# A change to a kernel

A Trainium2 kernel in Tile. Each change is traced through the code before it is run; then its result is given, and at the end why.

## The inputs

From the reference program:

~~~python
D_MODEL = 4096
BATCH = 1
SEQ = 256
DEPTH = 1
MIX_WIDTH = D_MODEL
ML_HEADS = 8
ML_DV = MIX_WIDTH // 2 // ML_HEADS
ML_DQK = ML_DV // 2
ML_WIDTH = ML_HEADS * ML_DV
ML_QK_WIDTH = ML_HEADS * ML_DQK
ML_CHUNK = 64
ML_CONV = 4
NSA_HEADS = 16
NSA_HD = (MIX_WIDTH - ML_WIDTH) // NSA_HEADS
NSA_GROUPS = 4
NSA_HPG = NSA_HEADS // NSA_GROUPS
NSA_WIDTH = NSA_HEADS * NSA_HD
NSA_KV_WIDTH = NSA_GROUPS * NSA_HD
CMP_STRIDE = 16
CMP_LEN = 2 * CMP_STRIDE
CMP_HIDDEN = 2 * NSA_HD
SEL_LEN = 64
SEL_TOPK = 16
SEL_QBLOCK = 64
WIN = 512
WIN_QBLOCK = 128
N_BRANCH = 3
REL_BUCKETS = 32
REL_MAX_DIST = 128
PLE_DIM = 256
EPS = 1e-6
NEG_INF = -1e30
FORCE_SCORE = 1e4
IN_SPLITS = (ML_QK_WIDTH, ML_QK_WIDTH, ML_WIDTH, ML_WIDTH, ML_WIDTH, ML_HEADS, ML_HEADS,
             NSA_WIDTH, NSA_KV_WIDTH, NSA_KV_WIDTH, NSA_KV_WIDTH, NSA_KV_WIDTH,
             NSA_KV_WIDTH, NSA_KV_WIDTH, NSA_HEADS * N_BRANCH, NSA_WIDTH)
IN_WIDTH = sum(IN_SPLITS)
_drawn_inputs = setup_inputs
def setup_inputs(seed: int = 0) -> dict:
    key = jax.random.key(seed)
    ks = jax.random.split(key, 20)
    L = DEPTH
    def nrm(k, shape, s):
        return s * jax.random.normal(k, shape, jnp.float32)
    return {
        'x': nrm(ks[0], (BATCH, SEQ, D_MODEL), 1.0),
        'p': nrm(ks[1], (DEPTH, BATCH, SEQ, PLE_DIM), 1.0),
        'norm_w': 1.0 + nrm(ks[2], (L, D_MODEL), 0.05),
        'w_in': nrm(ks[3], (L, D_MODEL, IN_WIDTH), D_MODEL ** -0.5),
        'ml_conv_w': nrm(ks[4], (L, ML_CONV, 2 * ML_QK_WIDTH), ML_CONV ** -0.5),
        'ml_i_bias': nrm(ks[5], (L, ML_HEADS), 0.1),
        'ml_f_bias': 3.0 + nrm(ks[6], (L, ML_HEADS), 0.5),
        'ml_head_norm_w': 1.0 + nrm(ks[7], (L, ML_HEADS, ML_DV), 0.05),
        'nsa_q_norm_w': 1.0 + nrm(ks[8], (L, NSA_HD), 0.05),
        'nsa_k_norm_w': 1.0 + nrm(ks[9], (L, N_BRANCH, NSA_HD), 0.05),
        'cmp_pe_k': nrm(ks[10], (L, CMP_LEN, NSA_HD), 0.1),
        'cmp_pe_v': nrm(ks[11], (L, CMP_LEN, NSA_HD), 0.1),
        'cmp_k_w1': nrm(ks[12], (L, CMP_LEN * NSA_HD, CMP_HIDDEN), (CMP_LEN * NSA_HD) ** -0.5),
        'cmp_k_w2': nrm(ks[13], (L, CMP_HIDDEN, NSA_HD), CMP_HIDDEN ** -0.5),
        'cmp_v_w1': nrm(ks[14], (L, CMP_LEN * NSA_HD, CMP_HIDDEN), (CMP_LEN * NSA_HD) ** -0.5),
        'cmp_v_w2': nrm(ks[15], (L, CMP_HIDDEN, NSA_HD), CMP_HIDDEN ** -0.5),
        'rel_bias': nrm(ks[16], (REL_BUCKETS, NSA_HEADS), 0.5),
        'w_out': nrm(ks[17], (L, MIX_WIDTH, D_MODEL), MIX_WIDTH ** -0.5),
        'ple_proj': nrm(ks[18], (L, PLE_DIM, D_MODEL), PLE_DIM ** -0.5),
        'ple_gate': nrm(ks[19], (L, D_MODEL, D_MODEL), D_MODEL ** -0.5),
    }
def setup_inputs(seed=0):
    import zlib
    import numpy as np
    out = dict(_drawn_inputs(seed))
    spreads = {}
    factors = {'ml_i_bias': 64.0,
     'ml_head_norm_w': 5.669,
     'nsa_q_norm_w': 8.0,
     'nsa_k_norm_w': 8.0,
     'cmp_pe_k': 8.0,
     'cmp_pe_v': 5.381,
     'rel_bias': 6.063}
    for name, (base, spread) in spreads.items():
        noise = np.random.default_rng([zlib.crc32(name.encode()), seed]).standard_normal(out[name].shape)
        drawn = base * np.exp(spread * noise) if base else spread * noise
        out[name] = __import__('jax').numpy.asarray(drawn.astype(out[name].dtype))
    for name, factor in factors.items():
        out[name] = (out[name] * factor).astype(out[name].dtype)
    return out
~~~

## The kernel

This version passes the check below.

~~~python
from collections import deque
from contextlib import ExitStack
import numpy as np
import concourse.bass as bass
import concourse.tile as tile
from concourse import mybir
from concourse._compat import with_exitstack
from concourse.masks import make_identity
F32 = mybir.dt.float32
F32R = mybir.dt.float32r
AF = mybir.ActivationFunctionType
OP = mybir.AluOpType
AX = mybir.AxisListType
S = 256
D = 4096
EPS = 1e-6
NEG = -1e30
NCMP = 15
HD = 128
COLS = {"kc": 10256, "vc": 10768, "ks": 11280, "vs": 11792, "kw": 12304, "vw": 12816}
COLS.update({f"nz{i}": 13376 + 512 * i for i in range(4)})
COLS.update({f"nq{i}": 8208 + 512 * i for i in range(4)})
COLS.update({f"mq{i}": 512 * i for i in range(2)})
COLS.update({f"mk{i}": 1024 + 512 * i for i in range(2)})
COLS.update({f"mv{i}": 2048 + 512 * i for i in range(4)})
COLS.update({f"mo{i}": 4096 + 512 * i for i in range(4)})
COLS.update({f"mz{i}": 6144 + 512 * i for i in range(4)})
ORDER = ["kc", "vc", "small", "ks", "kw", "vs", "vw",
         "nz0", "nq0", "nz1", "mz0", "nq1", "nz2", "mz1", "nq2", "nz3", "mz2", "nq3", "mz3",
         "mq0", "mk0", "mv0", "mv1", "mq1", "mk1", "mv2", "mv3", "mo0", "mo1", "mo2", "mo3"]
WIDE = [n for n in ORDER if n != "small"]
LOOK = 2
XN = (14, 17, 20, 23)
RAWB = 5
@with_exitstack
def hymba_block(ctx: ExitStack, tc: tile.TileContext, a, out: bass.AP):
    nc = tc.nc
    MM = nc.tensor.matmul
    cp = ctx.enter_context(tc.tile_pool(name="consts", bufs=1))
    wk = ctx.enter_context(tc.tile_pool(name="work", bufs=1))
    psp = ctx.enter_context(tc.tile_pool(name="psum", bufs=1, space=bass.MemoryType.PSUM))
    drp = ctx.enter_context(tc.tile_pool(name="dram", bufs=1, space=bass.MemoryType.DRAM))
    ctx.enter_context(tc.manual_schedule())
    def side(i, shape):
        return psp.tile(shape, F32, tag=f"sd{i}", name=f"sd{i}")
    def utile(shape):
        return wk.tile(shape, F32, tag="u", name="u", bufs=3)
    def sqtile(shape):
        return wk.tile(shape, F32, tag="sq", name="sq")
    def stile(shape):
        return wk.tile(shape, F32, tag="s", name="s", bufs=3)
    def pttile(shape):
        return wk.tile(shape, F32, tag="pt", name="pt", bufs=2)
    def small(shape, tag, bufs=2):
        return wk.tile(shape, F32, tag=tag, name=tag, bufs=bufs)
    def const(name, shape):
        t = cp.tile(shape, F32, name=name + "_c")
        nc.gpsimd.dma_start(t, a[name])
        return t
    nw = cp.tile([128, 32], F32, name="nw")
    nc.scalar.dma_start(nw, a["nw"])
    warm = utile([128, 512])
    nc.vector.memset(warm, 0.0)
    nc.scalar.activation(warm[:, 0:1], warm[:, 1:2], AF.Copy)
    wps = side(3, [128, 512])
    for _ in range(3):
        MM(wps, warm[:, 128:256], warm, start=True, stop=True)
    idn = cp.tile([128, 128], F32, name="idn")
    make_identity(nc, idn)
    epst = cp.tile([128, 1], F32, name="epst")
    nc.gpsimd.memset(epst, EPS)
    ones = cp.tile([8, 128], F32, name="ones")
    nc.gpsimd.memset(ones, 1.0)
    rel33 = cp.tile([33, 16], F32, name="rel33")
    nc.gpsimd.memset(rel33, NEG)
    nc.gpsimd.dma_start(rel33[0:32, :], a["rel"])
    oh = sqtile([33, 864])
    nc.gpsimd.dma_start(oh, a["onehot"])
    qnw = const("qnw", [128, 1])
    knw = const("knw", [128, 3])
    pe = const("pe", [128, 2, 32])
    gb = const("gbias", [8, 2])
    mask01 = const("mask01", [128, 2, NCMP])
    future = const("future", [128, 128])
    fold = const("fold", [128, 64])
    cwt = const("convw", [128, 16, 4])
    hnw = const("hnw", [128, 16])
    w2 = const("w2", [128, 4, 128])
    rt = cp.tile([128, 2], F32, name="rt")
    cw = cp.tile([128, 3], F32, name="cw")
    biasc = cp.tile([128, 23, 16], F32, name="biasc")
    nc.gpsimd.memset(biasc[:, 15:23], NEG)
    gi = cp.tile([128, 2, 64], F32, name="gi")
    sg = cp.tile([128, 2, 48], F32, name="sg")
    kct = cp.tile([128, 4, NCMP], F32, name="kct")
    vcmp = cp.tile([128, 4, 128], F32, name="vcmp")
    mrow = cp.tile([8, 256], F32, name="mrow")
    gt = cp.tile([128, 3, 8], F32, name="gt")
    em = cp.tile([128, 2, 8], F32, name="em")
    hss = cp.tile([128, 2, 8], F32, name="hss")
    rr = cp.tile([128, 2, 8], F32, name="rr")
    rext_d = drp.tile([16, 128, 384], F32, name="rext_d")
    fifo, urgent = deque(), deque()
    done = set()
    def step():
        for queue in (urgent, fifo):
            while queue:
                try:
                    next(queue[0])
                    return True
                except StopIteration:
                    queue.popleft()
        return False
    def require(flag):
        n = 0
        while flag not in done:
            n += 1
            assert step() and n < 10000, flag
    def rsqrt(dst, src, n):
        nc.scalar.activation(dst, src, AF.Sqrt, scale=1.0 / n, bias=epst[0:dst.shape[0]])
        nc.vector.reciprocal(dst, dst)
    def scaled(dst, ps, t, eng):
        if eng:
            nc.scalar.activation(dst, ps, AF.Copy, scale=rt[:, t:t + 1])
        else:
            nc.vector.tensor_scalar(dst, ps, rt[:, t:t + 1], None, op0=OP.mult)
    nat = [None] * 4
    def t_rms():
        ssq = small([128, 2, 4], "ssq")
        for j in range(4):
            while f"xn{j}" not in done:
                yield
            for t in range(2):
                nc.scalar.activation(nat[j][:, t], nat[j][:, t], AF.Square, accum_out=ssq[:, t, j:j + 1])
                yield
        ss = small([128, 2], "ss")
        nc.vector.tensor_reduce(ss, ssq, axis=AX.X, op=OP.add)
        yield
        rsqrt(rt, ss, D)
        yield
    def t_tables():
        nc.vector.tensor_scalar(cw, knw, qnw[:, 0:1], HD ** -0.5, op0=OP.mult, op1=OP.mult)
        p0 = side(0, [16, 384])
        MM(p0, rel33, oh[:, 0:384], start=True, stop=True)
        p1 = side(1, [128, 15, 16])
        for c in range(15):
            i0 = 384 + 128 - 16 * c - 31 + 255
            MM(p1[:, c, :], oh[:, i0:i0 + 128], rel33, start=True, stop=True)
            if c % 5 == 4:
                yield
        rext = stile([16, 384])
        nc.vector.tensor_copy(rext, p0)
        nc.gpsimd.dma_start(rext_d, rext[:, None, :].to_broadcast([16, 128, 384]))
        nc.vector.tensor_copy(biasc[:, 0:15], p1)
        yield
    def evac_u(ps, flag):
        u = utile([128, 2, 512])
        scaled(u[:, 0], ps[0], 0, True)
        scaled(u[:, 1], ps[1], 1, False)
        done.add(flag)
        return u
    def transposed(u, t):
        p = side(t, [128, 4, 128])
        for i in range(4):
            nc.tensor.transpose(p[:, i, :], u[:, t, i * 128:(i + 1) * 128], idn)
        return p
    held = {}
    def t_c(ps, flag, kv):
        u = evac_u(ps, flag)
        yield
        ct = wk.tile([128, 4, 256], F32, tag="qt", name="ct", bufs=2)
        held[f"c{kv}"] = ct
        pp = [transposed(u, 0), transposed(u, 1)]
        yield
        nc.scalar.activation(ct[:, :, 0:128], pp[0], AF.Copy)
        nc.vector.tensor_copy(ct[:, :, 128:256], pp[1])
        yield
    xq = [None] * 4
    def t_xp():
        for q in range(4):
            raw = utile([128, 8, 120])
            for kv in range(2):
                o = 16 * (q // 2)
                v = held[f"c{kv}"][:, :, o:o + 240].rearrange("p g (b l) -> p g b l", l=16)
                l0 = 8 * (q % 2)
                for g in range(4):
                    nc.vector.tensor_tensor(
                        raw[:, :, kv * 60 + g * 15:kv * 60 + (g + 1) * 15].rearrange("p l b -> p b l"),
                        v[:, g, :, l0:l0 + 8],
                        pe[:, kv, None, 8 * q:8 * q + 8].to_broadcast([128, 15, 8]), op=OP.add)
                yield
            xq[q] = wk.tile([128, 2, 8, 120], F32R, tag=f"nat{q}", name=f"xq{q}")
            nc.scalar.activation(xq[q][:, 0], raw, AF.Copy)
            nc.vector.tensor_sub(xq[q][:, 1], raw, xq[q][:, 0])
            done.add(f"xq{q}")
            yield
    def t_small(ps, flag):
        st = stile([128, 256])
        nc.vector.tensor_copy(st, ps[0][:, 0:256])
        done.add(flag)
        yield
        p = side(0, [128, 2, 64])
        for t in range(2):
            MM(p[:, t, :], st[:, t * 128:(t + 1) * 128], fold, start=True, stop=True)
        yield
        for t in range(2):
            scaled(gi[:, t], p[:, t], t, t == 0)
        yield
        nc.scalar.activation(sg, gi[:, :, 16:64], AF.Sigmoid)
        yield
        p = side(0, [8, 2, 256])
        for t in range(2):
            for k in range(2):
                nc.tensor.transpose(p[:, k, t * 128:(t + 1) * 128], gi[:, t, 8 * k:8 * k + 8], idn)
        yield
        rows = sqtile([8, 4, 256])
        li, xf, na, ft = (rows[:, k] for k in range(4))
        nc.scalar.activation(li, p[:, 0], AF.Identity, bias=gb[:, 0:1])
        nc.scalar.activation(xf, p[:, 1], AF.Identity, bias=gb[:, 1:2])
        nc.vector.scalar_tensor_tensor(na, xf, -1.0, xf, op0=OP.mult, op1=OP.min)
        nc.vector.tensor_scalar_min(xf, xf, 0.0)
        yield
        nc.scalar.activation(na, na, AF.Exp)
        nc.scalar.activation(na, na, AF.Ln, bias=1.0)
        yield
        nc.vector.tensor_sub(xf, xf, na)
        for t in range(2):
            c = slice(t * 128, (t + 1) * 128)
            nc.vector.tensor_tensor_scan(ft[:, c], ones, xf[:, c], 0.0, OP.mult, OP.add)
        yield
        nc.vector.tensor_sub(li, li, ft)
        nc.vector.tensor_tensor_scan(mrow[:, 0:128], li[:, 0:128], li[:, 0:128], 0.0, OP.max, OP.max)
        c0 = small([8, 1], "c0", 1)
        nc.vector.tensor_add(c0, ft[:, 127:128], mrow[:, 127:128])
        nc.vector.tensor_tensor_scan(mrow[:, 128:256], li[:, 128:256], li[:, 128:256], c0, OP.max, OP.max)
        yield
        gx = na[:, 0:128]
        nc.vector.tensor_scalar(gx, li[:, 0:128], ft[:, 127:128], None, op0=OP.add)
        nc.vector.tensor_add(ft, ft, mrow)
        yield
        p = side(1, [128, 5, 8])
        for i, src in enumerate((li[:, 0:128], gx, li[:, 128:256], ft[:, 0:128], ft[:, 128:256])):
            nc.tensor.transpose(p[:, i, :], src, idn[0:8, 0:8])
        yield
        nc.vector.tensor_copy(gt, p[:, 0:3, :])
        nc.scalar.activation(em, p[:, 3:5, :], AF.Exp, scale=-1.0)
        yield
    def normed(u):
        sq = sqtile([128, 8, 128])
        v = u.rearrange("p t (h d) -> p (t h) d", d=128)
        nc.scalar.activation(sq, v, AF.Square)
        yield
        ss = small([128, 8], "ss8")
        nc.vector.tensor_reduce(ss, sq, axis=AX.X, op=OP.add)
        yield
        nc.scalar.activation(ss, ss, AF.Sqrt, scale=1.0 / HD, bias=epst)
        yield
        nc.vector.reciprocal(ss, ss)
        nc.vector.tensor_tensor(v, v, ss[:, :, None].to_broadcast([128, 8, 128]), op=OP.mult)
        yield
    def t_k(ps, flag, br):
        u = evac_u(ps, flag)
        yield
        if br == 0:
            held["kT"] = wk.tile([128, 4, 2, 256], F32, tag="a", name="kT")
        kt = held["kT"]
        yield from normed(u)
        pp = [transposed(u, 0), transposed(u, 1)]
        yield
        nc.scalar.activation(kt[:, :, br, 0:128], pp[0], AF.Copy, scale=cw[:, br + 1:br + 2])
        nc.vector.tensor_scalar(kt[:, :, br, 128:256], pp[1], cw[:, br + 1:br + 2], None, op0=OP.mult)
        yield
    def t_v(ps, flag, br):
        if br == 0:
            held["v"] = wk.tile([128, 2, 2, 512], F32, tag="b", name="vsw")
        for t in range(2):
            scaled(held["v"][:, t, br], ps[t], t, t == 0)
        done.add(flag)
        yield
    def t_cmp(ps):
        hs = pttile([120, 512])
        nc.scalar.activation(hs, ps, AF.Silu)
        hp = sqtile([128, 2, 4, 128])
        nc.gpsimd.memset(hp, 0.0)
        yield
        p = side(0, [128, 4, 120])
        for c in range(4):
            nc.tensor.transpose(p[:, c, :], hs[:, c * 128:(c + 1) * 128], idn[0:120, 0:120])
        yield
        hk = stile([128, 2, 60])
        nc.vector.tensor_copy(hk, p[:, 0:2, 0:60])
        for h in range(4):
            for c in range(2):
                nc.vector.tensor_copy(hp[:, c, :, 32 * h:32 * h + NCMP],
                                      p[:, 2 + c, 60:120].rearrange("p (g b) -> p g b", b=NCMP))
            if h % 2:
                yield
        pk = side(1, [60, 128])
        pv = side(2, [128, 4, 128])
        for c in range(2):
            MM(pk, hk[:, c, :], w2[:, c, :], start=(c == 0), stop=(c == 1))
        for g in range(4):
            for c in range(2):
                MM(pv[:, g, :], hp[:, c, g, :], w2[:, 2 + c, :], start=(c == 0), stop=(c == 1))
        yield
        ss = small([128, 1], "ss1")
        kn = stile([60, 128])
        nc.scalar.activation(kn, pk, AF.Square, accum_out=ss[0:60])
        nc.scalar.activation(vcmp, pv, AF.Copy)
        yield
        rsqrt(ss[0:60], ss[0:60], HD)
        kn = stile([60, 128])
        nc.scalar.activation(kn, pk, AF.Copy, scale=ss[0:60, 0:1])
        yield
        p = side(3, [128, 60])
        nc.tensor.transpose(p, kn, idn[0:60, 0:60])
        yield
        nc.vector.tensor_scalar(kct, p.rearrange("p (g b) -> p g b", b=NCMP), cw[:, 0:1], None, op0=OP.mult)
        yield
    def t_nz(ps, flag, i):
        j = 2 + i // 2
        if i % 2 == 0:
            nat[j] = wk.tile([128, 2, 1024], F32, tag=f"nat{j}", name=f"y{j}")
        c = (i % 2) * 512
        for t in range(2):
            nc.scalar.activation(nat[j][:, t, c:c + 512], ps[t], AF.Silu, scale=rt[:, t:t + 1])
        done.add(flag)
        yield
    def t_nq(ps, flag, g):
        u = evac_u(ps, flag)
        yield
        yield from normed(u)
        pp = [transposed(u, 0), transposed(u, 1)]
        yield
        qt = wk.tile([128, 4, 256], F32, tag="qt", name="qt", bufs=2)
        nc.scalar.activation(qt[:, :, 0:128], pp[0], AF.Copy)
        nc.vector.tensor_copy(qt[:, :, 128:256], pp[1])
        tb = {}
        def load_tb(h):
            tb[h] = wk.tile([128, 256], F32, tag="tb", name="tb", bufs=3)
            nc.gpsimd.dma_start(tb[h], bass.AP(tensor=rext_d.tensor,
                                               offset=rext_d.offset + (4 * g + h) * 128 * 384 + 127,
                                               ap=[[383, 128], [1, 256]]))
        for h in range(2):
            load_tb(h)
        yield
        pc = side(0, [128, 8, NCMP])
        for t in range(2):
            for h in range(4):
                MM(pc[:, 4 * t + h, :], qt[:, h, t * 128:(t + 1) * 128], kct[:, g, :], start=True, stop=True)
        yield
        sc = small([128, 8, 32], "sc", 1)
        nc.gpsimd.memset(sc, 0.0)
        scv = sc[:, :, 0:NCMP]
        for t in range(2):
            nc.vector.tensor_tensor(scv[:, 4 * t:4 * t + 4], pc[:, 4 * t:4 * t + 4],
                                    biasc[:, 8 - 8 * t:23 - 8 * t, 4 * g:4 * g + 4].rearrange("p c h -> p h c"), op=OP.add)
        m8 = small([128, 8], "mx8")
        nc.vector.tensor_reduce(m8, scv, axis=AX.X, op=OP.max)
        nc.vector.tensor_tensor(scv, scv, m8[:, :, None].to_broadcast([128, 8, NCMP]), op=OP.subtract)
        yield
        nc.scalar.activation(scv, scv, AF.Exp)
        yield
        sm = small([128, 8], "sm8")
        nc.vector.tensor_reduce(sm, scv, axis=AX.X, op=OP.add)
        nc.vector.reciprocal(sm, sm)
        sg4 = sg.rearrange("p t (h b) -> p t h b", b=3)
        nc.vector.tensor_tensor(sm.rearrange("p (t h) -> p t h", t=2), sm.rearrange("p (t h) -> p t h", t=2),
                                sg4[:, :, 4 * g:4 * g + 4, 0], op=OP.mult)
        nc.vector.tensor_tensor(scv, scv, sm[:, :, None].to_broadcast([128, 8, NCMP]), op=OP.mult)
        for t in range(2):
            nc.vector.tensor_tensor(scv[:, 4 * t:4 * t + 4], scv[:, 4 * t:4 * t + 4],
                                    mask01[:, t, None, :].to_broadcast([128, 4, NCMP]), op=OP.mult)
        yield
        pp = side(1, [128, 2, 128])
        for t in range(2):
            nc.tensor.transpose(pp[:, t, :], sc[:, 4 * t:4 * t + 4, :].rearrange("p h c -> p (h c)"), idn)
        yield
        pct = small([128, 2, 128], "pct", 1)
        nc.vector.tensor_copy(pct, pp)
        o = [side(2, [128, 4, 128]), side(3, [128, 4, 128])]
        kt, v = held["kT"], held["v"]
        units = [(h, t) for h in range(4) for t in range(2)]
        sb, mx, sums, ptb, psd = {}, {}, {}, {}, {}
        def scores(i):
            h, t = units[i]
            n = 128 * (t + 1)
            psd[i] = side(0, [128, 2, n])
            MM(psd[i], qt[:, h, t * 128:(t + 1) * 128], kt[:, g, :, 0:n], start=True, stop=True)
            if t == 0 and h + 2 < 4:
                load_tb(h + 2)
        def bias_max(i):
            h, t = units[i]
            n = 128 * (t + 1)
            sb[i] = stile([128, 2, n])
            bias = tb[h] if t else tb[h][:, 128:256]
            nc.vector.tensor_tensor(sb[i], psd[i], bias[:, None, :].to_broadcast([128, 2, n]), op=OP.add)
            mx[i] = small([128, 2], "mx2", 3)
            nc.vector.tensor_reduce(mx[i], sb[i], axis=AX.X, op=OP.max, negate=True)
        def expo(i):
            sums[i] = small([128, 2], "sm2", 3)
            for b in range(2):
                nc.scalar.activation(sb[i][:, b], sb[i][:, b], AF.Exp, bias=mx[i][:, b:b + 1],
                                     accum_out=sums[i][:, b:b + 1])
        def coef(i):
            h, t = units[i]
            nc.vector.reciprocal(sums[i], sums[i])
            nc.vector.tensor_mul(sums[i], sums[i], sg4[:, t, 4 * g + h, 1:3])
        def scale(i):
            for b in range(2):
                nc.scalar.activation(sb[i][:, b], sb[i][:, b], AF.Copy, scale=sums[i][:, b:b + 1])
        def trans(i):
            h, t = units[i]
            psd[i] = side(1, [128, 2, t + 1, 128])
            for b in range(2):
                for s in range(t + 1):
                    nc.tensor.transpose(psd[i][:, b, s, :], sb[i][:, b, s * 128:(s + 1) * 128], idn)
        def copy_pt(i):
            h, t = units[i]
            ptb[i] = pttile([128, 2, t + 1, 128])
            nc.vector.tensor_copy(ptb[i], psd[i])
        def pv(i):
            h, t = units[i]
            MM(o[t][:, h, :], pct[32 * h:32 * h + NCMP, t, :], vcmp[32 * h:32 * h + NCMP, g, :],
               start=True, stop=False)
            for b in range(2):
                for s in range(t + 1):
                    MM(o[t][:, h, :], ptb[i][:, b, s, :], v[:, s, b, g * 128:(g + 1) * 128],
                       start=False, stop=(b == 1 and s == t))
        def at(f, i):
            if 0 <= i < 8:
                f(i)
        for i in range(11):
            at(scores, i)
            at(scale, i - 2)
            at(expo, i - 1)
            at(copy_pt, i - 3)
            yield
            at(coef, i - 1)
            at(bias_max, i)
            at(trans, i - 2)
            at(pv, i - 3)
            yield
        y = nat[2 + g // 2]
        for t in range(2):
            yc = y[:, t, (g % 2) * 512:(g % 2) * 512 + 512]
            nc.vector.tensor_tensor(yc, o[t].rearrange("p h d -> p (h d)"), yc, op=OP.mult)
        yield
    def t_mqk(ps, flag, k, j):
        u = evac_u(ps, flag)
        yield
        pp = [transposed(u, 0), transposed(u, 1)]
        c = utile([128, 4, 259])
        nc.gpsimd.memset(c[:, :, 0:3], 0.0)
        yield
        nc.scalar.activation(c[:, :, 3:131], pp[0], AF.Copy)
        nc.vector.tensor_copy(c[:, :, 131:259], pp[1])
        yield
        acc = sqtile([128, 4, 256])
        for h in range(4):
            w = cwt[:, 8 * k + 4 * j + h]
            nc.vector.tensor_scalar(acc[:, h], c[:, h, 0:256], w[:, 0:1], None, op0=OP.mult)
            for i in range(1, 4):
                nc.vector.scalar_tensor_tensor(acc[:, h], c[:, h, i:i + 256], w[:, i:i + 1], acc[:, h],
                                               op0=OP.mult, op1=OP.add)
            yield
        r = wk.tile([128, 4, 256], F32, tag="qt", name="mqk", bufs=2)
        nc.scalar.activation(r, acc, AF.Silu)
        held[f"m{k}"] = r
        yield
    def t_mv(ps, flag, j):
        if j % 2 == 0:
            held["mv"] = wk.tile([128, 2, 4, 257], F32, tag="b", name="mv")
            nc.gpsimd.memset(held["mv"][:, :, :, 256:257], 1.0)
        for t in range(2):
            scaled(held["mv"][:, t, 2 * (j % 2):2 * (j % 2) + 2, 0:256],
                   ps[t].rearrange("p (h d) -> p h d", d=256), t, t == 0)
        done.add(flag)
        yield
    def t_mlstm(j):
        q, k, v = held["m0"], held["m1"], held["mv"]
        for hl in range(4):
            h = 4 * j + hl
            mb = side(0, [128, 2, 128])
            MM(mb.rearrange("p a b -> p (a b)"), idn[0:8, h:h + 1].to_broadcast([8, 128]), mrow, start=True, stop=True)
            ps = side(1, [128, 3, 128])
            MM(ps[:, 0:2, :].rearrange("p a b -> p (a b)"), k[:, hl, 0:128], q[:, hl, :], start=True, stop=True)
            MM(ps[:, 2, :], k[:, hl, 128:256], q[:, hl, 128:256], start=True, stop=True)
            yield
            w = stile([128, 3, 128])
            tm = stile([128, 2, 128])
            nc.vector.tensor_tensor(tm, mb, future[:, None, :].to_broadcast([128, 2, 128]), op=OP.add)
            nc.scalar.activation(w[:, 1], mb[:, 1], AF.Exp, bias=gt[:, 1, h:h + 1], scale=-1.0)
            yield
            nc.scalar.activation(w[:, 0], tm[:, 0], AF.Exp, bias=gt[:, 0, h:h + 1], scale=-1.0)
            nc.scalar.activation(w[:, 2], tm[:, 1], AF.Exp, bias=gt[:, 2, h:h + 1], scale=-1.0)
            yield
            sc = pttile([128, 3, 128])
            nc.vector.scalar_tensor_tensor(sc, ps, 128 ** -0.5, w, op0=OP.mult, op1=OP.mult)
            yield
            n = [side(2, [128, 257]), side(3, [128, 257])]
            MM(n[0], sc[:, 0], v[:, 0, hl, :], start=True, stop=True)
            MM(n[1], sc[:, 1], v[:, 0, hl, :], start=True, stop=False)
            MM(n[1], sc[:, 2], v[:, 1, hl, :], start=False, stop=True)
            yield
            y = nat[h // 4]
            dn = small([128, 2], "dn")
            for t in range(2):
                den = n[t][:, 256:257]
                d = dn[:, t:t + 1]
                nc.vector.tensor_tensor(d, den, em[:, t, h:h + 1], op=OP.max)
                nc.vector.scalar_tensor_tensor(d, den, -1.0, d, op0=OP.mult, op1=OP.max)
            nc.vector.reciprocal(dn, dn)
            for t in range(2):
                yc = y[:, t, (h % 4) * 256:(h % 4) * 256 + 256]
                nc.vector.scalar_tensor_tensor(yc, n[t][:, 0:256], dn[:, t:t + 1], yc, op0=OP.mult, op1=OP.mult)
            yield
            jk = stile([128, 2, 256])
            for t in range(2):
                nc.scalar.activation(jk[:, t], n[t][:, 0:256], AF.Square, scale=dn[:, t:t + 1],
                                     accum_out=hss[:, t, h:h + 1])
            yield
        hs = slice(4 * j, 4 * j + 4)
        rsqrt(rr[:, :, hs], hss[:, :, hs], 256)
        yield
    def t_mz(ps, flag, j):
        if j % 2 == 0:
            nat[j // 2] = wk.tile([128, 2, 1024], F32, tag=f"nat{j // 2}", name=f"y{j // 2}")
        c = (j % 2) * 512
        for t in range(2):
            nc.scalar.activation(nat[j // 2][:, t, c:c + 512], ps[t], AF.Silu, scale=rt[:, t:t + 1])
        done.add(flag)
        yield
    def t_mo(ps, flag, j):
        u = utile([128, 2, 512])
        for t in range(2):
            nc.scalar.activation(u[:, t], ps[t], AF.Sigmoid, scale=rt[:, t:t + 1])
        done.add(flag)
        yield
        for t in range(2):
            for h in (2 * j, 2 * j + 1):
                yc = nat[h // 4][:, t, (h % 4) * 256:(h % 4) * 256 + 256]
                nc.vector.scalar_tensor_tensor(yc, yc, rr[:, t, h:h + 1], u[:, t, (h % 2) * 256:(h % 2) * 256 + 256],
                                               op0=OP.mult, op1=OP.mult)
        yield
    sh, sl = [None] * 8, [None] * 8
    def new_stat(c):
        sh[c] = wk.tile([128, 4, 256], F32R, tag=f"sh{c}", name=f"sh{c}")
        sl[c] = wk.tile([128, 4, 256], F32R, tag=f"sl{c}", name=f"sl{c}")
    def t_stat(chunks, weighted):
        def trans(c, col0, gate, flag):
            src, o = nat[col0 // 1024], col0 % 1024
            pp = [side(2 * (c % 2) + half, [128, 2, 256]) for half in range(2)]
            for i in range(4):
                for t in range(2):
                    k = o + i * 128
                    nc.tensor.transpose(pp[i // 2][:, i % 2, t * 128:(t + 1) * 128], src[:, t, k:k + 128], idn)
            return pp
        def split(pp, c, col0, gate, flag):
            new_stat(c)
            for half in range(2):
                p = pp[half]
                if col0 // 128 in weighted:
                    for i in range(2):
                        k = 2 * half + i
                        wc = hnw[:, col0 // 128 + k:col0 // 128 + k + 1]
                        nc.scalar.activation(sh[c][:, k], p[:, i], AF.Copy, scale=wc)
                        nc.vector.scalar_tensor_tensor(sl[c][:, k], p[:, i], wc, sh[c][:, k],
                                                       op0=OP.mult, op1=OP.subtract)
                else:
                    hs = slice(2 * half, 2 * half + 2)
                    nc.scalar.activation(sh[c][:, hs], p, AF.Copy)
                    nc.vector.tensor_sub(sl[c][:, hs], p, sh[c][:, hs])
            done.add(flag)
        last = None
        for ch in chunks:
            while ch[2] not in done:
                yield
            pp = trans(*ch)
            if last:
                split(*last)
            last = (pp, *ch)
            yield
        split(*last)
        yield
    units = []
    def gemm_unit(src, mm, pre=None, post=None, narrow=False):
        units.append(dict(src=src, mm=mm, pre=pre, post=post, narrow=narrow))
    ngroup = [0]
    evq = []
    def wide_group(name, w, stat_flag, post, marks=None, after=None):
        flag = f"ev_{name}"
        box = {}
        prev = evq[-2] if len(evq) >= 2 else None
        evq.append(flag)
        def start():
            if prev:
                require(prev)
            box["ps"] = [psp.tile([128, 512], F32, tag=f"mm{t}", name=f"mm{t}", bufs=2) for t in range(2)]
        for u in range(16):
            def mm(hi, lo, u=u):
                for j in range(2):
                    c, k = divmod(2 * u + j, 4)
                    first, last = (u == 0 and j == 0), (u == 15 and j == 1)
                    for s, m, st in ((sh, hi, first), (sl, hi, False)):
                        for t in range(2):
                            MM(box["ps"][t], s[c][:, k, t * 128:(t + 1) * 128], m[:, j, :], start=st, stop=False)
                    for t in range(2):
                        MM(box["ps"][t], sh[c][:, k, t * 128:(t + 1) * 128], lo[:, j, :], start=False, stop=last)
            def pre(u=u):
                if u == 0:
                    start()
                if stat_flag and u % 2 == 0:
                    require(f"{stat_flag}{u // 2}")
            def fin(u=u):
                if marks and u % 2:
                    done.add(f"{marks}{u // 2}")
                if u == 15:
                    post(box["ps"], flag)
            gemm_unit(w[u], mm, pre, fin)
            if after:
                after(u)
    def add(*gens):
        fifo.extend(gens)
    xraw = {}
    def split_x(k):
        c, kk = divmod(k, 4)
        if kk == 0:
            new_stat(c)
        x = xraw[c][:, kk]
        nc.scalar.activation(sh[c][:, kk], x, AF.Copy, scale=nw[:, k:k + 1])
        nc.vector.scalar_tensor_tensor(sl[c][:, kk], x, nw[:, k:k + 1], sh[c][:, kk],
                                       op0=OP.mult, op1=OP.subtract)
    def p1_post(name):
        kind, i = name[:2], name[2:]
        i = int(i) if i.isdigit() else 0
        def post(ps, flag):
            if name == "kc":
                add(t_c(ps, flag, 0))
            elif name == "vc":
                add(t_c(ps, flag, 1), t_xp())
            elif name in ("ks", "kw"):
                add(t_k(ps, flag, int(name == "kw")))
            elif name in ("vs", "vw"):
                add(t_v(ps, flag, int(name == "vw")))
            elif kind == "nz":
                urgent.append(t_nz(ps, flag, i))
            elif kind == "nq":
                add(t_nq(ps, flag, i))
            elif kind in ("mq", "mk"):
                add(t_mqk(ps, flag, int(kind == "mk"), i))
            elif kind == "mv":
                add(t_mv(ps, flag, i))
                if i % 2:
                    add(t_mlstm(i // 2))
            elif kind == "mz":
                urgent.append(t_mz(ps, flag, i))
            elif kind == "mo":
                add(t_mo(ps, flag, i))
                ch = [(c, (c * 512 + 2048) % 4096, f"p1_{c}", f"y{c}") for c in range(8)]
                if i == 2:
                    add(t_stat(ch[:7], range(16)))
                if i == 3:
                    add(t_stat(ch[7:], range(16)))
        return post
    def small_group():
        flag = "ev_small"
        box = {}
        prev = evq[-2]
        evq.append(flag)
        def pre():
            require(prev)
            box["ps"] = [psp.tile([128, 512], F32, tag=f"mm{t}", name=f"mm{t}", bufs=2) for t in range(2)]
        for u in range(4):
            def mm(hi, lo, u=u):
                for j in range(8):
                    c, k = divmod(8 * u + j, 4)
                    MM(box["ps"][0][:, 0:256], hi[:, j], sh[c][:, k], start=(u == 0 and j == 0), stop=False,
                       skip_group_check=True)
                    MM(box["ps"][0][0:64, 0:256], hi[:, j, 0:64], sl[c][:, k], start=False, stop=(u == 3 and j == 7),
                       skip_group_check=True)
            gemm_unit(a["w_small"][u], mm, pre if u == 0 else None,
                      (lambda: add(t_small(box["ps"], flag))) if u == 3 else None, narrow=True)
    cbox = {}
    def cmp_unit(u):
        def pre():
            if u == 0:
                cbox["ps"] = side(3, [120, 512])
            if u % 4 == 0:
                require(f"xq{u // 4}")
        def mm(hi, lo):
            o = cbox["ps"]
            for j in range(2):
                l = 2 * u + j
                x = xq[l // 8]
                MM(o, x[:, 0, l % 8, :], hi[:, j, :], start=(l == 0), stop=False)
                MM(o, x[:, 1, l % 8, :], hi[:, j, :], start=False, stop=False)
                MM(o, x[:, 0, l % 8, :], lo[:, j, :], start=False, stop=(l == 31))
        gemm_unit(a["w1"][u], mm, pre, (lambda: add(t_cmp(cbox["ps"]))) if u == 15 else None)
    for name in ORDER:
        if name == "small":
            small_group()
        else:
            wide_group(name, a["w_in"][WIDE.index(name)], None, p1_post(name),
                       marks="p1_" if name == ORDER[-1] else None,
                       after=cmp_unit if name == "vw" else None)
    start2 = len(units)
    def load_x(n):
        held[f"x{n}"] = utile([128, 2, 512])
        nc.gpsimd.dma_start(held[f"x{n}"], a["x"][:, n * 512:(n + 1) * 512].rearrange("(t p) c -> p t c", p=128))
    def t_x1(ps, flag, n):
        if n % 2 == 0:
            nat[n // 2] = wk.tile([128, 2, 1024], F32, tag=f"nat{n // 2}", name=f"x1_{n // 2}")
        for t in range(2):
            nc.vector.tensor_add(nat[n // 2][:, t, (n % 2) * 512:(n % 2) * 512 + 512], ps[t], held[f"x{n}"][:, t])
        done.add(flag)
        if n + 2 < 8:
            load_x(n + 2)
        yield
    def p2_post(n):
        def post(ps, flag):
            add(t_x1(ps, flag, n))
            ch = [(c, c * 512, f"p2_{c}", f"r{c}") for c in range(8)]
            if n == 6:
                add(t_stat(ch[:7], ()))
            if n == 7:
                add(t_stat(ch[7:], ()))
        return post
    for n in range(8):
        wide_group(f"o{n}", a["w_out"][n], "y" if n == 0 else None, p2_post(n), marks="p2_" if n == 7 else None)
    pbox = {}
    def proj_unit(n):
        def mm(hi, lo):
            ps = [side(2 * (n % 2) + t, [128, 512]) for t in range(2)]
            ph, pl = held["ph"], held["pl"]
            for t in range(2):
                tk = slice(t * 128, (t + 1) * 128)
                for j in range(2):
                    MM(ps[t], ph[:, j, tk], hi[:, j, :], start=(j == 0), stop=False)
                    MM(ps[t], pl[:, j, tk], hi[:, j, :], start=False, stop=False)
                    MM(ps[t], ph[:, j, tk], lo[:, j, :], start=False, stop=(j == 1))
            pbox[n] = ps
        gemm_unit(a["ple_proj"][n], mm, (lambda: require("r7")) if n == 0 else None)
    def t_p():
        pr = pttile([128, 2, 256])
        nc.gpsimd.dma_start(pr, a["p"])
        yield
        ph = wk.tile([128, 2, 256], F32R, tag="a", name="ph")
        pl = wk.tile([128, 2, 256], F32R, tag="b", name="pl")
        nc.scalar.activation(ph, pr, AF.Copy)
        nc.vector.tensor_sub(pl, pr, ph)
        held["ph"], held["pl"] = ph, pl
        yield
    def t_out(ps, flag, n):
        u = utile([128, 2, 512])
        for t in range(2):
            nc.scalar.activation(u[:, t], ps[t], AF.Sigmoid)
        done.add(flag)
        if n < 7:
            yield
        for t in range(2):
            nc.vector.tensor_tensor(u[:, t], u[:, t], pbox[n][t], op=OP.mult)
            nc.vector.tensor_add(u[:, t], u[:, t], nat[n // 2][:, t, (n % 2) * 512:(n % 2) * 512 + 512])
            (nc.gpsimd if n < 7 else nc.sync).dma_start(out[t * 128:(t + 1) * 128, n * 512:(n + 1) * 512], u[:, t])
            if n < 7:
                yield
    for n in range(8):
        wide_group(f"g{n}", a["ple_gate"][n], "r" if n == 0 else None,
                   lambda ps, flag, n=n: add(t_out(ps, flag, n)), after=lambda u, n=n: proj_unit(n) if u == 7 else None)
    raws, splits = {}, {}
    def load(n):
        if n < 16:
            c, k = n // 2, 2 * (n % 2)
            if k == 0:
                xraw[c] = utile([128, 4, 256])
            nc.sync.dma_start(xraw[c][:, k:k + 2], a["xt"][c, :, k:k + 2])
        raws[n] = wk.tile([128, 8, 64] if units[n]["narrow"] else [128, 2, 512], F32, tag="raw", name="raw", bufs=RAWB)
        if n == 0:
            for j in range(2):
                nc.sync.dma_start(raws[n][:, j], units[n]["src"][:, j])
        else:
            nc.sync.dma_start(raws[n], units[n]["src"])
        if n in XN:
            j = XN.index(n)
            nat[j] = wk.tile([128, 2, 1024], F32, tag=f"nat{j}", name=f"xn{j}")
            nc.sync.dma_start(nat[j], a["x"][:, j * 1024:(j + 1) * 1024].rearrange("(t p) c -> p t c", p=128))
    def split(n):
        r = raws.pop(n)
        if n == 0:
            hi = wk.tile([128, 2, 512], F32R, tag="whi", name="whi", bufs=LOOK + 1)
            lo = wk.tile([128, 2, 512], F32R, tag="wlo", name="wlo", bufs=LOOK + 1)
            for j in range(2):
                split_x(j)
                nc.scalar.activation(hi[:, j], r[:, j], AF.Copy)
                nc.vector.tensor_sub(lo[:, j], r[:, j], hi[:, j])
            splits[n] = (hi, lo)
            return
        if n < 16:
            split_x(2 * n)
            split_x(2 * n + 1)
        if n - 1 in XN:
            done.add(f"xn{XN.index(n - 1)}")
        if units[n]["narrow"]:
            hl = wk.tile([128, 8, 128], F32R, tag="whi", name="whl", bufs=LOOK + 1)
            nc.scalar.activation(hl[:, :, 0:64], r, AF.Copy)
            nc.vector.tensor_sub(hl[:, :, 64:128], r, hl[:, :, 0:64])
            splits[n] = (hl, None)
            return
        hi = wk.tile([128, 2, 512], F32R, tag="whi", name="whi", bufs=LOOK + 1)
        lo = wk.tile([128, 2, 512], F32R, tag="wlo", name="wlo", bufs=LOOK + 1)
        nc.scalar.activation(hi, r, AF.Copy)
        nc.vector.tensor_sub(lo, r, hi)
        splits[n] = (hi, lo)
    N = len(units)
    nload = 0
    while nload < RAWB:
        load(nload)
        nload += 1
    add(t_tables(), t_rms())
    for n in range(LOOK):
        split(n)
        load(nload)
        nload += 1
    for n in range(N):
        if n + LOOK < N:
            split(n + LOOK)
        if nload < N:
            load(nload)
            nload += 1
        if n == start2 + 4:
            add(t_p())
            load_x(0)
            load_x(1)
        un = units[n]
        if un["pre"]:
            un["pre"]()
        un["mm"](*splits.pop(n))
        if un["post"]:
            un["post"]()
        if n >= 3:
            step()
    while step():
        pass
def _bucket(dist):
    n = np.maximum(dist, 0)
    nf = np.maximum(n, 1).astype(np.float32)
    large = 16 + (np.log(nf / np.float32(16)) / np.float32(np.log(8.0)) * np.float32(16)).astype(np.int32)
    return np.where(n < 16, n, np.minimum(large, 31))
def _onehot():
    d = np.concatenate([255 - np.arange(384), np.arange(480) - 255])
    o = np.zeros((33, d.size), np.float32)
    o[np.where(d < 0, 32, _bucket(d)), np.arange(d.size)] = 1.0
    return o
def _blocks(w, cols, roll=0):
    k = w.shape[0]
    o = np.empty((len(cols), k // 256, 128, 2, 512), w.dtype)
    for g, c in enumerate(cols):
        b = w[:, c:c + 512]
        if roll:
            b = np.concatenate([b[roll:], b[:roll]])
        o[g] = b.reshape(k // 256, 2, 128, 512).transpose(0, 2, 1, 3)
    return o
def _layout(i):
    x = i["x"][0]
    w_in = i["w_in"][0]
    wide = [512 * n for n in range(8)]
    c = np.ascontiguousarray
    t = np.arange(256)[:, None]
    valid = (t >= 16 * np.arange(NCMP)[None] + 31).astype(np.float32)
    ar = {
        "x": c(x),
        "xt": c(x.T.reshape(8, 4, 128, 256).transpose(0, 2, 1, 3)),
        "w_in": _blocks(w_in, [COLS[n] for n in WIDE]),
        "w_out": _blocks(i["w_out"][0], wide, 2048),
        "ple_gate": _blocks(i["ple_gate"][0], wide),
        "ple_proj": _blocks(i["ple_proj"][0], wide)[:, 0],
        "p": c(i["p"][0, 0].T.reshape(2, 128, 256).transpose(1, 0, 2)),
        "w_small": c(np.concatenate([w_in[:, 8192:8208], w_in[:, 13328:13376]], 1)
                     .reshape(4, 8, 128, 64).transpose(0, 2, 1, 3)),
        "w1": c(np.concatenate([i["cmp_k_w1"][0], i["cmp_v_w1"][0]], 1)
                .reshape(16, 2, 128, 512).transpose(0, 2, 1, 3)),
        "w2": c(np.concatenate([i["cmp_k_w2"][0], i["cmp_v_w2"][0]], 0).reshape(4, 128, 128).transpose(1, 0, 2)),
        "nw": c(i["norm_w"][0].reshape(32, 128).T),
        "rel": c(i["rel_bias"]),
        "onehot": _onehot(),
        "qnw": c(i["nsa_q_norm_w"][0].reshape(128, 1)),
        "knw": c(i["nsa_k_norm_w"][0].T),
        "pe": c(np.stack([i["cmp_pe_k"][0].T, i["cmp_pe_v"][0].T], 1)),
        "gbias": c(np.stack([i["ml_i_bias"][0], i["ml_f_bias"][0]], 1)),
        "mask01": c(valid.reshape(2, 128, NCMP).transpose(1, 0, 2)),
        "future": np.where(np.arange(128)[:, None] > np.arange(128)[None], np.float32(-NEG), np.float32(0)),
        "fold": np.concatenate([np.eye(64, dtype=np.float32)] * 2),
        "convw": c(i["ml_conv_w"][0].reshape(4, 16, 128).transpose(2, 1, 0)),
        "hnw": c(i["ml_head_norm_w"][0].reshape(16, 128).T),
    }
    return ar
def kernel(**inputs):
    import concourse.bacc as _bacc
    from concourse.bass_utils import run_bass_kernel_spmd as _run
    arrays = _layout({n: np.asarray(v) for n, v in inputs.items()})
    nc = _bacc.Bacc("TRN2", target_bir_lowering=False, num_devices=1)
    args = {n: nc.dram_tensor(f"in_{n}", v.shape, mybir.dt.from_np(v.dtype), kind="ExternalInput").ap()
            for n, v in arrays.items()}
    out = nc.dram_tensor("out_x", (S, D), F32, kind="ExternalOutput").ap()
    with tile.TileContext(nc) as tc:
        hymba_block(tc, args, out)
    r = _run(nc, [{f"in_{n}": v for n, v in arrays.items()}], core_ids=[0])
    return r.results[0]["out_x"].reshape(1, S, D)
~~~

## The check

Each version is built for the chip and then run in the instruction-level simulator with its race detector on. The run must end, and the outputs must be finite and agree with the reference within bounds. A version can fail by a data race, a semaphore race, a deadlock, NaN or inf, wrong values, a read of memory that it has not written, or a refusal by the build. The simulator fills memory that was never written with NaN and refuses most reads of bytes that still belong to an earlier tile. Tile gives a tile its slot at its first write; tiles of one tag take their slots in the order in which the code first writes them, while other ready work may be reordered; a deadlock over slots is found when the kernel is built.

## Change 1, to the kernel above

~~~diff
--- before.py
+++ after.py
@@ -30,7 +30,7 @@
          "mq0", "mk0", "mv0", "mv1", "mq1", "mk1", "mv2", "mv3", "mo0", "mo1", "mo2", "mo3"]
 WIDE = [n for n in ORDER if n != "small"]
 LOOK = 2
-XN = (14, 17, 20, 23)
+XN = (16, 19, 22, 25)
 RAWB = 5
 @with_exitstack
 def hymba_block(ctx: ExitStack, tc: tile.TileContext, a, out: bass.AP):
@@ -74,8 +74,6 @@
     rel33 = cp.tile([33, 16], F32, name="rel33")
     nc.gpsimd.memset(rel33, NEG)
     nc.gpsimd.dma_start(rel33[0:32, :], a["rel"])
-    oh = sqtile([33, 864])
-    nc.gpsimd.dma_start(oh, a["onehot"])
     qnw = const("qnw", [128, 1])
     knw = const("knw", [128, 3])
     pe = const("pe", [128, 2, 32])
@@ -139,6 +137,10 @@
         rsqrt(rt, ss, D)
         yield
     def t_tables():
+        oh = sqtile([33, 864])
+        nc.gpsimd.dma_start(oh, a["onehot"])
+        for _ in range(4):
+            yield
         nc.vector.tensor_scalar(cw, knw, qnw[:, 0:1], HD ** -0.5, op0=OP.mult, op1=OP.mult)
         p0 = side(0, [16, 384])
         MM(p0, rel33, oh[:, 0:384], start=True, stop=True)
@@ -641,6 +643,8 @@
                 add(t_c(ps, flag, 1), t_xp())
             elif name in ("ks", "kw"):
                 add(t_k(ps, flag, int(name == "kw")))
+                if name == "kw":
+                    add(t_tables())
             elif name in ("vs", "vw"):
                 add(t_v(ps, flag, int(name == "vw")))
             elif kind == "nz":
@@ -816,7 +820,7 @@
     while nload < RAWB:
         load(nload)
         nload += 1
-    add(t_tables(), t_rms())
+    add(t_rms())
     for n in range(LOOK):
         split(n)
         load(nload)
~~~

### Trace

1. Hunks in order.
 - `XN` moves from (14, 17, 20, 23) to (16, 19, 22, 25): the unit indices at which the x tiles `xn0..xn3` (tags `nat0..3`) are loaded.
 - The `oh = sqtile([33, 864])` tile (tag `sq`, one slot) and its DMA leave the prologue.
 - `t_tables` gains that tile and DMA plus four bare yields, ahead of the `cw` write, `p0` (tag `sd0`), `p1` (tag `sd1`), `rext` (tag `s`), the `rext_d` store and `biasc`.
 - `p1_post` for `kw` now adds `t_tables()` after `t_k`.
 - The startup `add(t_tables(), t_rms())` becomes `add(t_rms())`.

2. XN. After the prologue `nload` is 7, so trip n loads unit n+7 and splits unit n+2. Load 16 falls at n=9 and load 25 at n=18. `if n - 1 in XN: done.add(...)` fires in split(17) at n=15, and for `xn3` in split(26) at n=24. Could a `require` run before that and spin? The first one is `small_group`'s `require(prev)`, prev = `evq[-2]` = `ev_kc`, at unit 32 (kc is 0–15, vc is 16–31). By n=32 all four flags are set. `t_rms` at the front of the fifo just yields until each flag. `xq` takes the `nat` tags only in `t_xp`, queued behind `t_rms`. The shift closes on the n=24 against n=32 count.

3. Queue order. `step()` runs `next(queue[0])` and moves on only after `StopIteration`, so fifo generators run strictly one after another; `urgent` holds only `nz`/`mz` work. With `ORDER` starting kc, vc, small, ks, kw, vs, vw, the fifo sequence becomes: `t_rms`, `t_c(kc)`, `t_c(vc)`, `t_xp`, `t_small`, `t_k(ks)`, `t_k(kw)`, `t_tables`, `t_v(vs)`, `t_v(vw)`, `t_cmp`, and so on.

4. What does `t_tables` produce, and who consumes it first? Outputs: `cw`, `biasc[:, 0:15]`, `rext_d`.
 - `rext_d` is read by `load_tb` in `t_nq`, well after `t_tables`.
 - `biasc` is read in `t_nq` too, also after.
 - `cw[:, 0:1]` is read in `t_cmp`, behind `t_tables` in the fifo.
 - `cw[:, br + 1:br + 2]` is read in `t_k`. That one needs a trace.

5. `t_k` for ks, br=0: `evac_u`, `normed`, two `transposed` calls, then `nc.scalar.activation(kt[:, :, br, 0:128], pp[0], AF.Copy, scale=cw[:, br + 1:br + 2])` and a `tensor_scalar` with `cw[:, 1:2]`. Is there any earlier write to `cw`? `cw = cp.tile([128, 3], ...)` only declares it; no memset or DMA targets it. The sole writer is `nc.vector.tensor_scalar(cw, knw, qnw[:, 0:1], ...)` inside `t_tables`.

6. Could `t_tables` still be emitted first, say by a drain? It is added only when kw's unit 15 posts, directly after `add(t_k(... kw))`, so both `t_k` generators stand ahead of it in the fifo. `t_k(ks)` must exhaust, then `t_k(kw)`, before the first `next` on `t_tables`, and four further yields precede the `cw` write. Thus both K transforms, reading columns 1 and 2, are traced before any write to `cw`. Dependencies follow the traced order: a read with no earlier write has no producer to wait on, and the later write becomes a write after read. No reordering can supply the value.

7. Consequence: `cw` is a tile of its own in `consts`, with no first write yet, so the scale operand reads never-written bytes. Under the check this is a read of memory not written. If the read were let through, the fill would be NaN and would spread through `kt` to the scores; the unwritten read itself comes first. Whether the build itself objects to a tile read before it has a slot cannot be told from the printed lines.

8. Remaining places. `oh` in tag `sq`: the preceding user in trace order is `normed`'s `sq` for kw, consumed by its `tensor_reduce` before `t_tables` starts, and the next is `hp` in `t_cmp`; `oh`'s last readers are the `p1` matmuls, ahead of it. `rext` in tag `s` has its store as last reader. `sd0`/`sd1` sit between kw's `pp` tiles, already evacuated, and `t_cmp`'s uses; `cmp_unit` holds `sd3`, which `t_tables` does not touch. `rel33` is written by memset and DMA in the prologue. No further fault there.

9. Weighing: the `XN` shift and the `sq` move hold. The move of `t_tables` behind both `t_k` generators leaves `cw` unwritten at its first two readers on every schedule. The forecast is failure by a read of never-written memory, with NaN as its lesser alternative label and a build refusal as a smaller one.

Verdict before the run: it reads memory that it has not written, or goes out of bounds (chance of passing: 2 in 100).

### Result

The version read memory that it had not written, or went out of bounds.

~~~text
RuntimeError: Attempt to read data for sbuf tensor cw_110 (id: 23) accessed memory that's uninitialized
~~~

## Trying a fix

Step 6 already found this: the message's `cw_110`, SBUF tensor id 23, is the `cw` tile whose only write sits in `t_tables`, now behind both `t_k` generators. A repair must supply that write ahead of `t_k(ks)`; `t_rms`, still first in the fifo, gives it its old place.

~~~diff
--- before.py
+++ after.py
@@ -125,4 +125,5 @@
     nat = [None] * 4
     def t_rms():
+        nc.vector.tensor_scalar(cw, knw, qnw[:, 0:1], HD ** -0.5, op0=OP.mult, op1=OP.mult)
         ssq = small([128, 2, 4], "ssq")
         for j in range(4):
@@ -142,5 +143,4 @@
         for _ in range(4):
             yield
-        nc.vector.tensor_scalar(cw, knw, qnw[:, 0:1], HD ** -0.5, op0=OP.mult, op1=OP.mult)
         p0 = side(0, [16, 384])
         MM(p0, rel33, oh[:, 0:384], start=True, stop=True)
~~~

`t_rms` exhausts before any `t_k` starts, so all three columns of `cw` are written before their readers, from `knw` and `qnw` loaded in the prologue. No tile or slot is added. `biasc[:, 0:15]` and `rext_d` stay in the late `t_tables`, still ahead of `t_nq`. The remaining risk is a fault hidden by the first one, in the late use of tags `sq`, `sd0` or `s`; the fifo order speaks against it. Chance of passing: 93 in 100.

The patched version passed the check.

The run confirms that `cw` written at the head of `t_rms` reaches all its readers; the patched version was not run on a chip. It cures the fault and keeps every hunk of the change, moving one line and adding no wait between the transforms. Nothing of the deferral of `oh`, `biasc` and `rext_d` is given up. The prologue, after the `cw` tile is made, would serve as well. The `XN` hunk was not tested alone.

## Why change 1 failed

Dependencies follow the traced order, so a write traced later cannot feed a read traced earlier. Before the change, `add(t_tables(), t_rms())` at startup put the write ahead of both K transforms. A chip would be harmed too (not run): by the code, the selected and window keys would be scaled by leftover SBUF bytes on every schedule.

The trace in hindsight. The forecast was right. Step 5 decided it, by finding the sole writer; step 6 closed it with the queue order, and both hold. The counts in step 2 hold as well: `nload` is 7 after the prologue, loads 16 and 25 fall at n=9 and n=18, and `xn3` is flagged at n=24, before the `require` at unit 32. The open doubt in step 7 is settled: the build accepted the kernel, and the simulator stopped at the uninitialized read rather than reporting NaN. Step 8 named no second fault, and the run of the patched version, which keeps the new place of the `oh` DMA, shows none.

To carry over. When a generator that fills several constants is moved later in an in-order work queue, list every tile it writes and check that each one's first reader still stands behind it; here `biasc` and `rext_d` did, and `cw` did not.
